# A change to a kernel

A Trainium2 kernel in raw Bass. Each change is traced through the code before it is run; then its result is given, and at the end why.

## The inputs

From the reference program:

~~~python
D_MODEL = 1024
BATCH = 1
SEQ = 1024
DEPTH = 1
DEC_BATCH = 8
DEC_SEQ = 1
PAST_LEN = 4096
PAGE_SIZE = 128
N_GROUPS = 4
W_GRP = D_MODEL // N_GROUPS
HEAD_DIM = 64
H_A = W_GRP // HEAD_DIM
H_C = W_GRP // HEAD_DIM
H_M = 4
HEAD_DIM_M = W_GRP // H_M
G_B = 4
GB_DIM = W_GRP // G_B
CHUNK = 128
QBLK = 128
C_PAIRS = ((128, 1), (512, 4), (2048, 16))
C_WIN = 2048
N_MEM = 256
N_BUCKETS = 32
MAX_DIST = 2048
CONV_W = 3
D_FF = ((8 * D_MODEL // 3 + 127) // 128) * 128
FORGET_BIAS_MEAN = 2.0
EPS = 1e-6
NEG = -1e30
PROJ_WIDTHS = (W_GRP, W_GRP, W_GRP, H_A, W_GRP, W_GRP, W_GRP, W_GRP, W_GRP, W_GRP)
D_IN = sum(PROJ_WIDTHS)
kernel_name = 'hybrid_fox_sgu_dilated_mem_decoder_step'
_drawn_inputs = setup_inputs
def setup_inputs(seed: int = 0) -> dict:
    key = jax.random.key(seed)
    ks = iter(jax.random.split(key, 40))
    def nrm(shape, scale=1.0):
        return scale * jax.random.normal(next(ks), shape, jnp.float32)
    n_pages = PAST_LEN // PAGE_SIZE
    n_used = DEC_BATCH * n_pages
    n_pool = n_used + (n_used + 3) // 4
    cw = min(C_WIN, PAST_LEN)
    page_table = jax.random.permutation(next(ks), n_pool)[:n_used].reshape(DEC_BATCH, n_pages).astype(jnp.int32)
    return {
        'x_prompt': nrm((BATCH, SEQ, D_MODEL)),
        'x_sample': nrm((DEC_BATCH, DEC_SEQ, D_MODEL)),
        'mem_prompt': nrm((BATCH, N_MEM, D_MODEL)),
        'cache_a_k': nrm((DEPTH, n_pool, PAGE_SIZE, H_A, HEAD_DIM)),
        'cache_a_v': nrm((DEPTH, n_pool, PAGE_SIZE, H_A, HEAD_DIM)),
        'cache_a_logf': jax.nn.log_sigmoid(FORGET_BIAS_MEAN + nrm((DEPTH, n_pool, PAGE_SIZE, H_A))),
        'cache_c_k': nrm((DEPTH, DEC_BATCH, cw, H_C, HEAD_DIM)),
        'cache_c_v': nrm((DEPTH, DEC_BATCH, cw, H_C, HEAD_DIM)),
        'cache_mem_k': nrm((DEPTH, DEC_BATCH, N_MEM, H_M, HEAD_DIM_M)),
        'cache_mem_v': nrm((DEPTH, DEC_BATCH, N_MEM, H_M, HEAD_DIM_M)),
        'state_ffn_conv': nrm((DEPTH, DEC_BATCH, CONV_W - 1, 2 * D_FF)),
        'page_table': page_table,
        'norm_mix': 1.0 + nrm((DEPTH, D_MODEL), 0.02),
        'w_in': nrm((DEPTH, D_MODEL, D_IN), D_MODEL ** -0.5),
        'b_forget': FORGET_BIAS_MEAN + nrm((DEPTH, H_A), 0.5),
        'qk_gain': 1.0 + nrm((DEPTH, 6, HEAD_DIM), 0.02),
        'w_spatial': nrm((DEPTH, G_B, CHUNK, CHUNK), CHUNK ** -0.5),
        'b_spatial': 1.0 + nrm((DEPTH, G_B, CHUNK), 0.1),
        'rel_bias': nrm((N_BUCKETS, H_C), 0.1),
        'norm_mem': 1.0 + nrm((DEPTH, D_MODEL), 0.02),
        'w_mem_kv': nrm((DEPTH, D_MODEL, 2 * W_GRP), D_MODEL ** -0.5),
        'norm_out': 1.0 + nrm((DEPTH, D_MODEL), 0.02),
        'w_out': nrm((DEPTH, D_MODEL, D_MODEL), D_MODEL ** -0.5),
        'norm_ffn': 1.0 + nrm((DEPTH, D_MODEL), 0.02),
        'w_up': nrm((DEPTH, D_MODEL, 2 * D_FF), D_MODEL ** -0.5),
        'conv_w': nrm((DEPTH, CONV_W, 2 * D_FF), CONV_W ** -0.5),
        'conv_b': nrm((DEPTH, 2 * D_FF), 0.02),
        'w_down': nrm((DEPTH, D_FF, D_MODEL), D_FF ** -0.5),
    }
def setup_inputs(seed=0):
    import zlib
    import numpy as np
    out = dict(_drawn_inputs(seed))
    spreads = {}
    factors = {'norm_mix': 2.825,
     'norm_mem': 2.837,
     'norm_out': 3.573,
     'norm_ffn': 2.936,
     'conv_b': 5.106}
    for name, (base, spread) in spreads.items():
        noise = np.random.default_rng([zlib.crc32(name.encode()), seed]).standard_normal(out[name].shape)
        drawn = base * np.exp(spread * noise) if base else spread * noise
        out[name] = jnp.asarray(drawn.astype(out[name].dtype))
    for name, factor in factors.items():
        out[name] = (out[name] * factor).astype(out[name].dtype)
    return out
~~~

## The kernel

This version passes the check below. Parts that the changes do not touch are left out, as marked.

~~~python
import math
import numpy as np
import concourse.bass as bass
from concourse import mybir
from concourse.alu_op_type import AluOpType as ALU
from contextlib import ExitStack
P = 128
DM, SEQ, NSAMP, NMEM = 1024, 1024, 8, 256
COLS = NSAMP + SEQ
KC = DM // P
NT = SEQ // P
WG, HD, NH = 256, 64, 4
# ... lines 13 to 22 left out
ATT, DIL, MEMG = 0, 1, 2
# ... lines 24 to 33 left out
def host_constants():
    c = {}
    r = np.arange(P)
    parts = [np.eye(P), np.ones((P, P)), (r[:, None] > r[None, :])]
# ... lines 38 to 44 left out
    parts += [lm, dm.reshape(P, 32), e8.reshape(P, 32), rs.reshape(P, 32)]
    c["ca"] = np.concatenate([np.asarray(p, np.float32) for p in parts], 1)
# ... lines 47 to 71 left out
def build(nc, t):
# ... lines 73 to 77 left out
    with ctx:
# ... lines 79 to 81 left out
        def at(name, shape, dt=f32, off=None):
# ... lines 83 to 87 left out
            assert o + size <= end, (name, o + size - end)
# ... lines 89 to 108 left out
        assert o <= cend, (o, cend)
# ... lines 110 to 118 left out
        assert o <= cur[0]
# ... lines 120 to 139 left out
        oN, o2 = at("oN", [P, NT, DM], f32, o2)
        att0 = o2
        toeC, o2 = at("toeC", [P, 2, SEQ], f32, o2)
        vst, o2 = at("vst", [P, 2, NT, 2, HD + 1], f32, o2)
        nm, o2 = at("nm", [P, 2, 3], f32, o2)
        rc, o2 = at("rc", [P, 2, 2], f32, o2)
# ... lines 146 to 150 left out
        assert o2 == R + 24576 * 2 + 2 * 2048
# ... lines 152 to 155 left out
        pts, o2 = at("pts", [P, 2, NT, P], f32, o2)
# ... lines 157 to 186 left out
        assert o5 <= x2off
# ... lines 188 to 196 left out
        assert o6 <= x2off, (o6, x2off)
        ps = ctx.enter_context(nc.psum_tensor("ps", [P, 8, 512], f32))
# ... lines 199 to 219 left out
        def S(name):
            if name not in sems:
                sems[name] = ctx.enter_context(nc.semaphore(name))
            return sems[name]
# ... lines 224 to 230 left out
        bank = {k: (6 if k[1] == "S" else prompt_no[k] % 4) for k in units}
        WID = [w for _, w in BLK] + [512]
        NORM = {0: (0, 8, 0), 3: (0, 8, 2), 4: (256, 4, 4), 5: (0, 4, 5)}
        COPY = {1: (0, 256), 4: (0, 256), 5: (256, 256)}
# ... lines 235 to 243 left out
        def xwhere(i):
            c0, w = ((516, NMEM), (0, 516), (516, 516))[i // 8]
            return slice(c0, c0 + w), w, i % 8, 1 if i < 8 else 0
# ... lines 247 to 264 left out
        def chunk_turns():
            turns = {u: [] for u in range(-1, NU)}
            for b in range(1, 5):
                for kc in range(KC):
                    turns[UI[(b - 1, kc if kc < 4 else 7)]].append(POS[b] * KC + kc)
# ... lines 270 to 281 left out
        for u_ in range(NU):
            acc_ += k_room[u_]
            while n_ < NKP and acc_ * NKP >= (n_ + 1) * sum(k_room.values()) * 0.999:
                K_AT[u_].append(n_)
                n_ += 1
        assert n_ == NKP
# ... lines 288 to 293 left out
        def load_pages(sp, pool, seq, group, slot, pages=range(4), dst=ring, sem="ring_ld"):
            for j in pages:
                page = sp.value_load(ptab[0:1, bass.ds(seq * PAGES + (group * 4 + j), 1)], min_val=0, max_val=NPOOL - 1)
                sp.dma_start(dst[:, slot, j, :], pool[bass.ds(page, 1)].rearrange("o p c -> p (o c)"))\
                    .then_inc(S(f"{sem}{slot}"), 16)
        def ck_rows(cache, c, b0):
            if c == 0:
                v = cache[0, b0:b0 + 4, 1920:2048]
            elif c == 1:
# ... lines 303 to 307 left out
        cm = [(DIL, c, b0) for b0 in (0, 4) for c in range(3)] + [(MEMG, c, b0) for b0 in (0, 4) for c in range(2)]
        NCM = len(cm)
        def cm_load(sp, dst, i, sem, key):
            g, c, b0 = cm[i]
            if g == DIL:
                src = ck_rows(t["cache_c_" + key], c, b0)
                n = CROWS[c]
            else:
                src = t["cache_mem_" + key][0, b0:b0 + 4, c * P:(c + 1) * P].rearrange("b r h e -> r b (h e)")
                n = P
            sp.dma_start(dst[0:n], src).then_inc(sem, 16)
        HEADS = [(ATT, hh) for hh in range(NH)] + [(MEMG, 0), (MEMG, 2)] + [(DIL, hh) for hh in range(NH)]
        PAIR = [0, 0, 1, 1, 2, 3, 4, 4, 5, 5]
        PAIR_GROUP = [ATT, ATT, MEMG, MEMG, DIL, DIL]
        STEPS = len(HEADS) * NT
        DORD = [4, 5, 6, 7, 0, 1, 2, 3]
        XT = [7, 6, 5, 4, 3, 2, 1, 0, "S"]
        SX = {0: 0, 2: 1, 3: 2, 1: 3}
        OCOL = {ATT: 0, DIL: WG, MEMG: 3 * WG}
        ALTERNATE = [7, 0, 6, 1, 5, 2, 4, 3]
        PREP_TWO = {0: "k0", 2: "k1", 4: "q1", 6: "q0"}
        PREP_MEM = {0: "k0", 3: "q0", 6: "q1"}
        def two(H):
            return HEADS[H][0] != MEMG
        def prep_piece(H, s):
            if H + 1 >= len(HEADS):
                return None
            return (PREP_TWO if two(H + 1) else PREP_MEM).get(s)
        def gcol(H, r0):
            return ssx[r0:r0 + HD, 11 + HEADS[H][0]:12 + HEADS[H][0]]
        def nblk(g):
            return qtile(g) + 1 if two(g // NT) else 4
        def qtile(g):
            H, s = divmod(g, NT)
            return s if not two(H) else ALTERNATE[s] if H + 1 < len(HEADS) else NT - 1 - s
# ... lines 343 to 348 stand in the diff
        NVA = NSAMP * PAGES // 4
        NV = NVA + NCM
        def vset(k):
            if k < NVA:
                return k // 8, k % 8 == 0, k % 8 == 7
            i = k - NVA
            ends = (3, 6, 8, 10)
            n = next(x for x in range(4) if i < ends[x])
            return 8 + n, i in (0, 3, 6, 8), i + 1 == ends[n]
        VA, VM = 28, 40
        M0, C0 = 4 * NT, 6 * NT
        v_step = [4 + k for k in range(VA)] + [M0 + (k - VA) * 16 // (VM - VA) for k in range(VA, VM)] + \
            [C0 + (k - VM) * 25 // (NV - VM) for k in range(VM, NV)]
        for k_ in range(32, NVA):
            v_step[k_] = max(v_step[k_], M0 + 6)
        def v_act(k):
            return 4 <= k < VA
        V_AT = {}
        for k_, g_ in enumerate(v_step):
            V_AT.setdefault(g_, []).append(k_)
        def v_total(k):
            return sum(32 if n < NVA else 16 for n in range(k % 4, k + 1, 4))
        def v_total_sp(k):
            return sum(16 if v_act(n) else 32 for n in range(k % 4, min(k + 1, NVA), 4))
        def v_total_act(k):
            return sum(16 for n in range(k % 4, min(k + 1, NVA), 4) if v_act(n))
        def k_total(n):
            return 64 * (n // 4 + 1) if n < NKA else 64 * (NKA // 4) + 16 * ((n - NKA) // 4 + 1)
        V_PAIR = {}
        for k_ in range(NVA):
            V_PAIR.setdefault(max(v_step[k_ - 4], 3) if k_ >= 4 else 0, []).append(k_)
        SET_END = {}
        for k_ in range(NV):
            if vset(k_)[2]:
                SET_END[v_step[k_]] = SET_END.get(v_step[k_], []) + [(vset(k_)[0], k_)]
        K_STEP = {1 + 2 * i: NKP + i for i in range(NKA - NKP)}
        GMAX = [(0, 0, 16, 7, 256), (0, 16, 32, 1, 0), (1, 0, 32, 1, 0), (2, 0, 32, 1, 0)]
# ... lines 386 to 390 left out
        def _(sp):
# ... lines 392 to 417 left out
            def outputs(k):
# ... lines 419 to 431 left out
                dst = {0: (scr_q[0], o_ka), 1: (o_va,), 3: (scr_q[1], o_kc), 4: (o_vc, scr_q[2]), 5: (o_mk, o_mv)}[b]
                for i, d in enumerate(dst):
                    sp.dma_start(d[r, :], z[:, i * WG:(i + 1) * WG]).then_inc(so, 16)
            def pair(x, hp):
                return x[:, hp * P:(hp + 1) * P].rearrange("(t p) c -> p t c", p=P)
            def qk_load(hp):
                grp, par = PAIR_GROUP[hp], hp % 2
                nk = 2 if grp == MEMG else NT
                qd, kd = (qst0, kst0) if hp == 0 else (qst[:, par], kst[:, par])
                sp.dma_start(qd[:, :, :], pair(scr_q[grp], hp % 2)).then_inc(S(f"qk_ld{par}"), 16)
                sp.dma_start(kd[:, 0:nk, :], pair((o_ka, o_kc, o_mk)[grp], hp % 2)).then_inc(S(f"qk_ld{par}"), 16)
            def toe_load(dst, row, sem):
                r = row + 3 if row else 0
                src = scr_r[r:r + 1, 0:SEQ]
                sp.dma_start(dst, bass.AP(src.tensor, src.offset, [[1, P], [1, SEQ]])).then_inc(S(sem), 16)
# ... lines 447 to 452 left out
            for u, k in enumerate(units):
# ... lines 454 to 487 left out
                if k == (3, 0):
                    sp.wait_ge(S("crow"), 3)
                    for half, parts in ((0, (0, 1)), (1, (2, 2))):
                        for i, part in enumerate(parts):
# ... lines 492 to 494 left out
            def v_load(hp):
                grp, par = PAIR_GROUP[hp], hp % 2
                nk = 2 if grp == MEMG else NT
                for a in range(2):
                    c = (hp % 2) * P + a * HD
                    src = (o_va, o_vc, o_mv)[grp][:, c:c + HD].rearrange("(t p) e -> p t e", p=P)
                    sp.dma_start(vst[:, par, 0:nk, a, 0:HD], src).then_inc(S(f"v_ld{par}"), 16)
# ... lines 502 to 515 left out
            for g in range(STEPS):
# ... lines 517 to 529 left out
                if g == 20:
                    sp.dma_start(oN[:, :, 2 * WG:3 * WG], scr_b.rearrange("(t p) c -> p t c", p=P)).then_inc(S("ob_ld"), 16)
# ... lines 532 to 534 left out
                if s == 0 and H in (2, 3, 4, 6):
                    sp.wait_ge(S("p_tp"), PN[{2: (1, "q0"), 3: (3, "q0"), 4: (4, "q1"), 6: (5, "q1")}[H]])
# ... lines 537 to 549 left out
                if g == 40:
                    for hh in range(2):
                        toe_load(toeC[:, hh, :], 1 + hh, f"toeC_ld{hh}")
# ... lines 553 to 584 left out
            sp.wait_ge(S("s_pv"), STEPS)
# ... lines 586 to 620 left out
        class LoopTargets:
            def __init__(self, eng, last):
                self.eng, self.reg, self.cur, self.base = eng, {}, {}, {}
                self.last = {name: (per, max(per, c)) for name, (per, c) in last.items()}
                for name, (per, c) in self.last.items():
                    self.reg[name] = eng.alloc_register(f"{name}_{len(targets)}")
                    targets.append(name)
                    eng.reg_mov(self.reg[name], c - per)
                    self.cur[name] = c - per
            def wait(self, name, c):
                c += self.base.get(name, 0)
                if c <= self.cur[name]:
                    return
                self.eng.reg_add(self.reg[name], self.reg[name], c - self.cur[name])
                self.cur[name] = c
                self.eng.wait_ge(S("const_ld"), 80)
                self.eng.wait_ge(S(name), self.reg[name])
            def end(self):
                for name, (per, c) in self.last.items():
                    assert self.cur[name] <= c, (name, self.cur[name], c)
# ... lines 641 to 646 left out
            def wait(self, name, c):
                if c > self.cur.get(name, 0):
                    self.cur[name] = c
                    self.eng.wait_ge(S(name), c)
# ... lines 651 to 666 left out
        def ocols(buf, x):
            tt = XT[x]
            c0, r = (0, NSAMP) if tt == "S" else (NSAMP + tt * P, P)
            return buf[:, :, c0:c0 + r].rearrange("p (b k) c -> p b k c", b=2)
# ... lines 671 to 676 left out
        def _(pe):
# ... lines 678 to 688 left out
            def stats(half):
# ... lines 690 to 700 left out
                for x, c0 in cols:
                    m = pe.matmul(ps[:, 7, 288 + x:289 + x], sacx[:, c0:c0 + P], ones[:, 0:1], start=True, stop=True)
# ... lines 703 to 730 left out
            def prep(H, piece):
                hp, i = PAIR[H], int(piece[1])
                src = (qst if piece[0] == "q" else kst)[:, hp % 2]
                bank_ = 3
                if hp == 0:
# ... lines 736 to 738 left out
                T_.wait(f"qk_ld{hp % 2}", 32 * (hp // 2 + 1))
                if H > 0 and (H, piece) != (1, "k0"):
                    T_.wait("p_lo", PN[(H, piece)] - 1)
                nb = 2 if piece == "k0" and not two(H) else 4
# ... lines 743 to 745 left out
            for u, k in enumerate(units):
# ... lines 747 to 759 left out
                elif bank[k] in (2, 3):
                    pe.wait_ge(S("rtab"), 4)
                c0 = 0 if tt == "S" else (516 + tt * P if b == 5 else NSAMP + tt * P)
                for kc in range(KC):
# ... lines 764 to 771 left out
                    lh, ll = hhi[:, kc, c0:c0 + P], hlo[:, kc, c0:c0 + P]
# ... lines 773 to 778 left out
                    elif kc == KC - 1:
# ... lines 780 to 806 left out
            def slot_free(g):
                if g >= 2:
                    T_.wait("s_nm" if two((g - 2) // NT) else "s_exp", g - 1)
            def qk(g):
                H, s = divmod(g, NT)
                W = P * nblk(g)
                if s == 1 and two(H):
                    T_.wait("p_lo", PN[(H, "q0")])
                if s == 4 and not two(H):
                    T_.wait("p_lo", PN[(H, "q1")])
                if s == 0:
                    T_.wait("p_lo", PN[(H, "q1" if two(H) else "q0")])
                    if HEADS[H][0] == ATT:
# ... lines 820 to 824 left out
                if g == 58:
                    T_.wait("mx", 4)
                p, bank_ = H % 2, 2 * (g % 2)
                if two(H):
                    K2 = HD + 2 if HEADS[H][0] == ATT else HD
                    q0 = qtile(g) * P
                    for c in range(0, W, 512):
                        w = min(512, W - c)
                        out = ps[:, bank_ + c // 512, 0:w]
                        pe.matmul(out, qhl[:, p, q0:q0 + P], khh[:, p, c:c + w], start=True, stop=False)
                        i = pe.matmul(out, q1c[0:K2, p, q0:q0 + P], klc[0:K2, p, c:c + w], start=False, stop=True)
                else:
                    q_ = qhl if s < 4 else q1c
                    for a in range(2):
                        q0, c = a * 512 + (s % 4) * P, a * NMEM
                        out = ps[:, bank_, c:c + NMEM]
                        pe.matmul(out, q_[:, p, q0:q0 + P], khh[:, p, c:c + NMEM], start=True, stop=False)
                        i = pe.matmul(out, q_[0:HD, p, q0:q0 + P], klc[0:HD, p, c:c + NMEM], start=False, stop=True)
                i.then_inc(S("s_qk"), 1)
            def tp(g):
                nb = nblk(g)
                T_.wait("s_exp", g + 1)
                T_.wait("s_eva", g)
                for j in range(min(nb, 4)):
                    i = pe.transpose(ps[:, 4, j * P:(j + 1) * P], lg[:, g % 2, j * P:(j + 1) * P], ident)
                i.then_inc(S("s_tpa"), 1)
                if nb > 4:
                    T_.wait("s_evb", big_to[g])
                    for j in range(4, nb):
                        i = pe.transpose(ps[:, 5, (j - 4) * P:(j - 3) * P], lg[:, g % 2, j * P:(j + 1) * P], ident)
                    i.then_inc(S("s_tpb"), 1)
            def pv_(g):
                H, s = divmod(g, NT)
                hp, nb = PAIR[H], nblk(g)
                T_.wait(f"v_ld{hp % 2}", 32 * (hp // 2 + 1))
# ... lines 860 to 873 stand in the diff
                n, first, final = vset(k)
                T_.wait("dve_set", 7)
                T_.wait(f"vr_ld{k % 4}", v_total(k))
                T_.wait(f"vs_ld{k % 4}", v_total_sp(k))
                T_.wait(f"va_ld{k % 4}", v_total_act(k))
                T_.wait("e_act", 1 if k < 32 else 2 if k < NVA else 3 if n < 10 else 4)
                if first:
                    T_.wait("acc_cp", n)
                for q in range(4):
                    if k < NVA:
                        e_, v = sA[:, k // 8, 4 * (k % 8) + q, :], vring[:, k % 4, q, :]
                    else:
                        grp, c, b0 = cm[k - NVA]
                        nk = CROWS[c] if grp == DIL else P
                        e_, v = (sC if grp == DIL else sM)[0:nk, c, b0 + q, :], vring[0:nk, k % 4, q, :]
                    m = pe.matmul(ps[32 * q:32 * q + NH, 7, 0:WG], e_, v, start=first, stop=final)
                m.then_inc(S("v_used"), 1)
            pe.wait_ge(S("dve_z"), len(dve_units))
            pe.wait_ge(S("act_z"), NU)
            pe.wait_ge(S("q_ones"), 1)
            def turn(x):
                tt = XT[x]
                T_.wait("o_scaled", x + 1)
                if x < 2:
# ... lines 898 to 904 stand in the diff
                    T_.wait("o_lo", (1, 2, 3, 5, 6, 8)[x - 3])
                r = NSAMP if tt == "S" else P
                for j in range(KC):
                    src = oS[:, j // 2, (j % 2) * P:(j % 2 + 1) * P] if tt == "S" else oN[:, tt, j * P:(j + 1) * P]
                    m = pe.transpose(OBANK(x, r)[:, j // 4, j % 4, :], src, ident[0:r, 0:r])
                m.then_inc(S("ot_pe"), 1)
            for g in range(STEPS + 3):
                if 0 <= g - 2 < STEPS:
                    tp(g - 2)
                H, s = divmod(g, NT)
                piece = prep_piece(H, s)
                if piece:
                    prep(H + 1, piece)
                if g < STEPS:
                    qk(g)
                mine = V_AT.get(g, ())
                late = [k for k in mine if any(vset(n)[1] for n in mine if n <= k)]
                for k in mine:
                    if k not in late:
                        v_sum(k)
                if g == STEPS - 6:
                    T_.wait("acc_cp", NSET)
                    T_.wait("esum", 3)
                    for x in range(3):
                        for h in range(NH):
                            m = pe.matmul(ps[0:NSAMP, 7, 8 * x + h:8 * x + h + 1], small[:, x, 32 + h:64:NH], ones[:, 0:1],
                                          start=True, stop=True)
                    m.then_inc(S("samp_pe"), 1)
                if 0 <= g - 3 < STEPS:
                    pv_(g - 3)
                for k in late:
                    v_sum(k)
                if g in TURN_MAX:
                    i = TURN_MAX[g]
                    grp, a, b, bank_, c0 = GMAX[i]
                    T_.wait("pm", i + 1)
                    T_.wait("s_nm", g)
                    pe.transpose(ps[0:b - a, bank_, c0:c0 + P], small[:, grp, a:b], ident).then_inc(S("mx_pe"), 1)
                if g in SEND_MAX:
                    i = SEND_MAX[g]
                    grp, a, b, bank_, c0 = GMAX[i]
                    T_.wait("mx", i + 1)
                    T_.wait("s_nm", g)
                    pe.matmul(ps[:, bank_, c0 + P:c0 + P + b - a], mxb[0:b - a, :], ident[0:b - a, 0:b - a], start=True, stop=True)\
                        .then_inc(S("mx_pe"), 1)
                if STEPS - 1 <= g < STEPS + 1:
                    turn(g - STEPS + 1)
# ... lines 952 to 974 left out
            pe.wait_ge(S("s_exp"), STEPS)
# ... lines 976 to 1020 left out
            for k in range(4):
# ... lines 1022 to 1024 left out
                elif k == 1:
# ... lines 1026 to 1058 left out
        def ffn_waits(e, last, G, T_, par):
            def w(name, base, per):
                if G == 0:
                    e.wait_ge(S(name), base - min(per, 4))
                elif T_ is None:
# ... lines 1064 to 1068 left out
        def _(act):
# ... lines 1070 to 1123 left out
            for u, k in enumerate(units):
# ... lines 1125 to 1134 left out
                dst = zdst(k)
                if b in COPY or b == 2:
                    if tt != "S":
                        wait_zo_free(act, k)
                    elif b == 1:
                        act.wait_ge(S("zs_norm"), 1)
                if b in COPY:
                    c0, w = COPY[b]
                    if b == 1 and tt == "S":
                        w = 260
                    m = act.activation(dst[:, c0:c0 + w], z[:, c0:c0 + w], ACT.Copy, scale=rx)
                if b == 2:
                    m = act.activation(dst[:, 0:512], z[:, :], ACT.Gelu_apprx_tanh, scale=rx)
                if b in NORM:
                    c0, nh, _g = NORM[b]
                    if NI[k] >= 2:
                        act.wait_ge(S("ss_dve"), NI[k] - 1)
                    m = act.activation(sq[0:r, NI[k] % 2, 0:nh * HD], z[:, c0:c0 + nh * HD], ACT.Square, scale=rx)
# ... lines 1153 to 1171 left out
            def hi(H, piece):
                T_.wait("p_tp", PN[(H, piece)])
                i, p = int(piece[1]), H % 2
                if not two(H):
# ... lines 1176 to 1196 left out
            def ex(g):
                W = P * nblk(g)
                T_.wait("s_nm", g + 1)
                if not two(g // NT):
                    T_.wait("s_tpa", g - 1)
                if two(g // NT):
# ... lines 1203 to 1208 left out
            def eva(g):
# ... lines 1210 to 1212 left out
                act.activation(pts[:, g % 2, 0:nb, :].rearrange("p b c -> p (b c)"), ps[:, 4, 0:nb * P],
# ... lines 1214 to 1221 left out
                v = sA[:, 4 * half:4 * half + 4].rearrange("p b g h -> p (b g h)")
                act.activation(v, v, ACT.Exp).then_inc(S("e_act"), 1)
            def samp_exp_cm(g, s_):
                T_.wait("sub", 2 + g)
                v = s_[:, :, :, :].rearrange("p c b h -> p (c b h)")
                act.activation(v, v, ACT.Exp).then_inc(S("e_act"), 1)
            def samp_exp_new():
                T_.wait("en_sub", 2)
                for g in range(2):
                    act.activation(small[0:8, g, 136:140], small[0:8, g, 136:140], ACT.Exp).then_inc(S("en_act"), 1)
            sq_no = [0]
            def o_square(x, tt):
                T_.wait("o_sq", sq_no[0])
                act.activation(osqj[:, :], oN[:, tt, x * WG:(x + 1) * WG], ACT.Square,
                               accum_out=sso[:, 8 * SX[x] + tt:8 * SX[x] + tt + 1]).then_inc(S("o_sq"), 1)
                sq_no[0] += 1
            def w_out_hi(d):
                act.wait_ge(S("wo_gain"), d + 1)
                if d >= 2:
                    act.wait_ge(S("out_pe"), d - 1)
                act.activation(wohi[:, d % 2], wost[d % 2][:, :, :], ACT.Copy).then_inc(S("wo_hi"), 1)
            def turn_hi(x):
                r = NSAMP if XT[x] == "S" else P
                act.wait_ge(S("ot_pe"), x + 1)
                act.activation(ocols(hhi, x), OBANK(x, r), ACT.Copy).then_inc(S("o_hi"), 1)
            for piece in FIRST:
                hi(0, piece)
            act.activation(fb[:, 0:1], fb[:, 0:1], ACT.Exp)
            for g in range(STEPS + 4):
                for n, k in SET_END.get(g - 1, ()):
                    set_copy(n, k)
                if 0 <= g - 2 < STEPS:
                    eva(g - 2)
                H, s = divmod(g, NT)
                piece = prep_piece(H, s)
# ... lines 1257 to 1263 stand in the diff
                if g == 73:
                    T_.wait("s_nm", 9 * NT)
                    w_out_hi(0)
                if STEPS <= g < STEPS + 2:
                    turn_hi(g - STEPS)
                for k in V_PAIR.get(g, ()):
                    if v_act(k):
                        T_.wait("v_used", k - 3)
                        load_pages(act, vpool, k // 8, k % 8, k % 4, (3,), vring, "va_ld")
                if g == 3:
                    samp_exp(0)
                if g == 36:
                    samp_exp(1)
                if g == 50:
                    samp_exp_cm(1, sC)
                    samp_exp_new()
                if g == 61:
                    samp_exp_cm(2, sM)
# ... lines 1282 to 1291 stand in the diff
            w_out_hi(1)
            def o_square_sample(g):
                act.wait_ge(S("o_sq"), 32 + g)
                act.activation(osq[0:8, g * WG:(g + 1) * WG], oS[:, g, :], ACT.Square,
                               accum_out=sso[0:8, 32 + g:33 + g]).then_inc(S("o_sq"), 1)
            for x in range(2, 5):
                turn_hi(x)
            act.wait_ge(S("oS"), 4)
            o_square_sample(0)
            o_square_sample(1)
            turn_hi(5)
            o_square_sample(2)
            o_square_sample(3)
            for x in range(6, 9):
                turn_hi(x)
            def up_hi(i, src):
                half, q4 = i // 2, i % 2
                act.activation(uhi[:, half, 4 * q4:4 * q4 + 4, :].rearrange("p k c -> p (k c)"), src, ACT.Copy)\
                    .then_inc(S("f_hi"), 1)
            def square_x2(d):
                act.wait_ge(S("x2_add"), d + 1)
                if d >= 1:
                    act.wait_ge(S("sacc"), d)
                act.activation(sqx[:, :], x2[:, DORD[d], :], ACT.Square).then_inc(S("sqx"), 1)
            for d in range(1, KC):
                if d >= 2:
                    w_out_hi(d)
                square_x2(d - 1)
                if d >= 4:
                    act.wait_ge(S("f0_ld"), 64)
                    up_hi(d - 4, fst0[:, d - 4])
            for n, kc in enumerate(DORD):
                act.wait_ge(S("o_used"), n + 1)
                if n == KC - 1:
                    act.wait_ge(S("x2_add"), KC)
# ... lines 1327 to 1391 left out
        def _(dve):
# ... lines 1393 to 1403 left out
            def tables():
                for s in (0, 2, 4):
                    link(dve.tensor_scalar(gq[:, s, :], gq[:, s, :], QSCALE, None, ALU.mult))
# ... lines 1407 to 1429 left out
            def x_lo(i):
                dve.wait_ge(S("x_hi"), i + 1)
                c, w, kc, g = xwhere(i)
                dve.scalar_tensor_tensor(out=hlo[:, kc, c], in0=xslot(i), scalar=gain[:, g, kc:kc + 1],
                                         in1=hhi[:, kc, c].bitcast(f32), op0=ALU.mult, op1=ALU.subtract)\
# ... lines 1435 to 1444 left out
            def second_half():
# ... lines 1446 to 1452 left out
                link(dve.tensor_tensor_scan(lscan[:, :], lmask[:, :], flat, 0.0, ALU.mult, ALU.add))
                sc = lscan[:, :].rearrange("p (s g) -> p s g", g=PAGES)
                dve.tensor_tensor(lmask[:, :].rearrange("p (s g) -> p s g", g=PAGES),
                                  sc[:, :, PAGES - 1:PAGES].broadcast_to([P, 2 * NH * P // PAGES, PAGES]), sc, ALU.subtract)\
                    .then_inc(S("lsuf"), 1)
                dve.wait_ge(S("rs_row"), 2)
            def k_mul(n):
                kv = ring[:, n % 4]
                dve.tensor_tensor(kv, kv, qb[:, n // 8:n // 8 + 1, :].broadcast_to([P, 4, WG]), ALU.mult).then_inc(S("k_mul"), 1)
# ... lines 1462 to 1466 left out
            def reduce_sq(k):
                c0, nh, g0 = NORM[k[0]]
# ... lines 1469 to 1474 left out
            def finish_norm(k):
                c0, nh, g0 = NORM[k[0]]
                r, i = rows(k), NI[k]
                dst = zdst(k)[:, c0:c0 + nh * HD]
# ... lines 1479 to 1481 left out
                z = zview(k)[:, c0:c0 + nh * HD].rearrange("p (h e) -> p h e", e=HD)
                if k[1] != "S":
                    wait_zo_free(dve, k)
                dve.scalar_tensor_tensor(out=dst.rearrange("p (h e) -> p h e", e=HD), in0=z, scalar=rsx[0:r, xi(k):xi(k) + 1],
                                         in1=rsn[0:r, i % 2, 0:nh].unsqueeze(2).broadcast_to([r, nh, HD]),
                                         op0=ALU.mult, op1=ALU.mult).then_inc(S("dve_z"), 1)
                dve.wait_ge(S("dve_z"), DI[k] + 1)
                gained = [a for a in range(nh // NH) if k[1] == "S" or g0 + a in (1, 3, 5)]
                for a in gained:
                    w = dst[:, a * WG:(a + 1) * WG].rearrange("p (h e) -> p h e", e=HD)
                    m = dve.tensor_tensor(w, w, gq[0:r, g0 + a:g0 + a + 1, :].broadcast_to([r, NH, HD]), ALU.mult)
# ... lines 1493 to 1499 left out
            def forget(k):
# ... lines 1501 to 1507 left out
                dve.scalar_tensor_tensor(out=out, in0=zview(k)[:, WG:WG + NH], scalar=rsx[0:r, xi(k):xi(k) + 1],
                                         in1=pv("bf", r), op0=ALU.mult, op1=ALU.add).then_inc(S("dve_z"), 1)
            def gate(tt):
# ... lines 1511 to 1514 left out
                for g in range(NH):
                    c = slice(g * HD, (g + 1) * HD)
                    m = dve.scalar_tensor_tensor(out=ob[:, tt % 2, c], in0=ps[:, 4 + tt % 2, c],
                                                 scalar=pv("bs")[:, g:g + 1], in1=zo[:, prompt_no[k] % 4, c],
                                                 op0=ALU.add, op1=ALU.mult)
# ... lines 1520 to 1524 left out
            def new_key(g):
# ... lines 1526 to 1528 left out
                link(dve.tensor_tensor(prod8[:, 0, :], zs[:, qo:qo + WG], zs[:, ko:ko + WG], ALU.mult))
# ... lines 1530 to 1537 left out
                link(dve.tensor_tensor(d, sn.unsqueeze(1).broadcast_to([8, 8, NH]),
# ... lines 1539 to 1547 left out
            def column_max(i):
                grp, a, b, bank_, c0 = GMAX[i]
                T_.wait("mx_pe", 2 * i + 1)
                link(dve.tensor_reduce(out=mx[0:b - a], in_=ps[0:b - a, bank_, c0:c0 + P], axis=AX.X, op=ALU.max))
                dve.tensor_scalar(mxb[0:b - a, :], ones[0:b - a, :], mx[0:b - a], None, ALU.mult).then_inc(S("mx"), 1)
            def max_copy(i):
                grp, a, b, bank_, c0 = GMAX[i]
                T_.wait("mx_pe", 2 * i + 2)
                dve.tensor_copy(small[:, grp, 64 + a:64 + b], ps[:, bank_, c0 + P:c0 + P + b - a]).then_inc(S("gmax"), 1)
            def subtract_a(half):
                T_.wait("gmax", half + 1)
                mb = small[:, 0, 64:96].rearrange("p (b h) -> p b h", b=8)
                for b in range(4 * half, 4 * half + 4):
                    i = dve.tensor_tensor(sA[:, b], sA[:, b], mb[:, b:b + 1, :].broadcast_to([P, PAGES, NH]), ALU.subtract)
                i.then_inc(S("sub"), 1)
            def subtract_cm(g):
# ... lines 1564 to 1568 left out
                dve.tensor_tensor(v, v, m.unsqueeze(1).broadcast_to([P, nc_, 32]), ALU.subtract).then_inc(S("sub"), 1)
            def new_weight(g):
                t3 = small[0:8, g, 96:128]
                link(dve.tensor_tensor(t3, small[0:8, g, 64:96], cv("e8", 8), ALU.mult))
# ... lines 1573 to 1591 left out
            for u, k in enumerate(units):
# ... lines 1593 to 1622 left out
                if k == (1, NT - 1):
                    dve.wait_ge(S("dve_z"), DI[k] + 1)
                    dve.scalar_tensor_tensor(out=fb[:, :], in0=fa[:, :], scalar=-1.0, in1=fa[:, :], op0=ALU.mult,
                                             op1=ALU.min).then_inc(S("forget"), 1)
                if k == (2, "S"):
# ... lines 1628 to 1631 left out
                    dve.tensor_tensor_scan(npre[:, :], cv("rs"), lf[:, 0:32], 0.0, ALU.mult, ALU.subtract)\
# ... lines 1633 to 1651 left out
            def lo(H, piece):
                T_.wait("p_hi", PN[(H, piece)])
                i, p = int(piece[1]), H % 2
                if not two(H):
                    for a in range(2):
                        r0 = a * HD
                        if piece[0] == "q":
                            q_, c = q1c if i else qhl, slice(a * 512, (a + 1) * 512)
                            m = dve.scalar_tensor_tensor(out=q_[HD:P, p, c], in0=ps[r0:r0 + HD, 3, 0:512], scalar=gcol(H, r0),
                                                         in1=q_[0:HD, p, c].bitcast(f32), op0=ALU.mult, op1=ALU.subtract)
# ... lines 1662 to 1668 left out
                if piece[0] == "q":
                    m = dve.scalar_tensor_tensor(out=qhl[HD:P, p, c], in0=ps[r0:r0 + HD, 3 if H else FIRST[piece], 0:512],
                                                 scalar=gcol(H, r0), in1=qhl[0:HD, p, c].bitcast(f32),
                                                 op0=ALU.mult, op1=ALU.subtract)
# ... lines 1673 to 1680 left out
            lo(0, "q1")
            lo(0, "q0")
            dve.memset(vst[:, :, :, :, HD:HD + 1].rearrange("p a t h e -> p (a t h) e"), 1.0).then_inc(S("dve_set"), 1)
            dve.memset(sso[:, :], 1.0)
            dve.memset(sC[:, :, :, :], NEG)
            dve.wait_ge(S("p_lo"), 4)
            dve.memset(ps[:, 7, 0:WG], 0.0).then_inc(S("dve_set"), 1)
            dve.wait_ge(S("ob_out0"), 64)
            dve.wait_ge(S("ob_out1"), 64)
            dve.wait_ge(S("crow_dram"), 64)
            def score(g):
                H, s = divmod(g, NT)
                grp, hh = HEADS[H]
                W = P * nblk(g)
                T_.wait("s_qk", g + 1)
                if two(H):
                    if grp == ATT:
                        T_.wait("toeA_ld", 16)
                        bias_ = toeA[:, 0:W][:, ::-1]
                    else:
                        T_.wait(f"toeC_ld{hh % 2}", 16 * (hh // 2 + 1))
                        bias_ = toeC[:, hh % 2, 0:W][:, ::-1]
                    if g >= 2:
                        T_.wait("s_tpa", g - 1)
                        T_.wait("s_tpb", big_to[g - 1])
                    dve.tensor_tensor_reduce(out=lg[:, g % 2, 0:W], in0=SBANK(g % 2)[:, 0:W], in1=bias_, scale=-1.0,
                                             scalar=3.0e38, op0=ALU.add, op1=ALU.min, accum_out=nm[:, g % 2, 0:1])\
                        .then_inc(S("s_nm"), 1)
                else:
                    T_.wait("s_exp", g - 1)
                    dve.tensor_reduce(out=nm[:, g % 2, 1:3], in_=SBANK(g % 2)[:, 0:W].rearrange("p (a c) -> p a c", a=2), axis=AX.X,
                                      op=ALU.max, negate=True).then_inc(S("s_nm"), 1)
            def evb(g):
                nb = nblk(g)
                if nb > 4:
                    T_.wait("s_tpb", big_to[g + 1])
                    T_.wait("s_pv", g - 1)
# ... lines 1718 to 1737 stand in the diff
                kv = ring[0:nk, i % 4]
                T_.wait("qb_ld", 32 if grp == DIL else 48)
                T_.wait(f"ring_ld{i % 4}", k_total(NKA + i))
                link(dve.tensor_tensor(kv, kv, qb[0:nk, b0:b0 + 4, :], ALU.mult))
                dst = (sC if grp == DIL else sM)[0:nk, c, b0:b0 + 4, :]
                dve.tensor_reduce(out=dst, in_=kv.rearrange("p b (h e) -> p (b h) e", e=HD), axis=AX.X, op=ALU.add)\
                    .then_inc(S("k_used"), 1)
            def dil_bias():
                T_.wait("k_used", NKA + 6)
                for c in range(3):
                    nk = CROWS[c]
                    m = dve.tensor_tensor(sC[0:nk, c], sC[0:nk, c], bsamp[0:nk, c:c + 1, :].broadcast_to([nk, 8, NH]),
                                          ALU.add)
                link(m)
            def w_out(d):
                dve.wait_ge(S(f"wo_ld{d % 2}"), 16 * (d // 2 + 1))
                g = gain[:, 2, :].unsqueeze(2).broadcast_to([P, KC, P])
                dve.tensor_tensor(wost[d % 2][:, :, :], wost[d % 2][:, :, :], g, ALU.mult).then_inc(S("wo_gain"), 1)
            def w_out_lo(d):
                dve.wait_ge(S("wo_hi"), d + 1)
                dve.tensor_tensor(wolo[:, d % 2], wost[d % 2][:, :, :], wohi[:, d % 2].bitcast(f32), ALU.subtract)\
                    .then_inc(S("wo_split"), 1)
            def scale_early(tt):
                T_.wait("rs_o", 2)
                dve.tensor_scalar(oN[:, tt, 0:WG], oN[:, tt, 0:WG], rso[:, tt:tt + 1], None, ALU.mult)
                v = oN[:, tt, 2 * WG:4 * WG].rearrange("p (g c) -> p g c", g=2)
                dve.tensor_tensor(v, v, rso[:, 8 + tt:24 + tt:8].unsqueeze(2).broadcast_to([P, 2, WG]), ALU.mult)
            def scale_last(x):
                tt = XT[x]
                T_.wait("rs_o", 3 if x < 2 else 4 if x < 5 else 5)
                dve.tensor_scalar(oN[:, tt, WG:2 * WG], oN[:, tt, WG:2 * WG], rso[:, 24 + tt:25 + tt], None, ALU.mult)\
                    .then_inc(S("o_scaled"), 1)
            u_, v_ = zs[:, BLK[2][0]:BLK[2][0] + WG], zs[:, BLK[2][0] + WG:BLK[2][0] + 2 * WG]
            def by_head(ap):
                return ap.rearrange("p (h e) -> p h e", e=HD)
            def bc(ap):
                return ap.unsqueeze(2).broadcast_to([8, NH, HD])
            def sample_gate():
                link(dve.tensor_tensor(by_head(prod8[:, 1, :]), by_head(v_), bc(pv("w00", 8)), ALU.mult))
                link(dve.tensor_tensor(by_head(prod8[:, 1, :]), by_head(prod8[:, 1, :]), bc(pv("b0", 8)), ALU.add))
                dve.tensor_tensor(oS[:, 2, :], prod8[:, 1, :], u_, ALU.mult).then_inc(S("oS"), 1)
                dve.wait_ge(S("oS"), 1)
            def sample_out(g):
# ... lines 1781 to 1790 left out
                if g < 2:
                    link(dve.tensor_tensor(dd, den, en, ALU.add))
                    link(dve.reciprocal(rd, dd))
                    link(dve.tensor_tensor(by_head(prod8[:, 0, :]), by_head(vv), bc(en), ALU.mult))
                    link(dve.tensor_tensor(prod8[:, 0, :], prod8[:, 0, :], acc, ALU.add))
                    dve.tensor_tensor(by_head(oS[:, pos, :]), by_head(prod8[:, 0, :]), bc(rd), ALU.mult)\
                        .then_inc(S("oS"), 1)
                    dve.wait_ge(S("oS"), g + 2)
                else:
                    link(dve.reciprocal(rd, den))
                    dve.tensor_tensor(by_head(oS[:, pos, :]), by_head(acc), bc(rd), ALU.mult).then_inc(S("oS"), 1)
# ... lines 1802 to 1805 left out
            for g in range(STEPS + 3):
                H, s = divmod(g, NT)
                if 0 <= g - 2 < STEPS:
                    evb(g - 2)
                if g < STEPS:
# ... lines 1811 to 1862 left out
                if g == STEPS - 3:
# ... lines 1864 to 1869 left out
                if g == STEPS - 2:
                    for x in range(2):
                        scale_last(x)
                if STEPS < g:
                    turn_lo(g - STEPS - 1)
            for x in range(2, 5):
                scale_last(x)
            dve.wait_ge(S("s_nm"), STEPS)
            dve.wait_ge(S("s_pv"), STEPS)
# ... lines 1879 to 1890 left out
            dve.tensor_tensor(oS[:, :, :], oS[:, :, :], rso[0:8, 32:36].unsqueeze(2).broadcast_to([8, 4, WG]), ALU.mult)\
# ... lines 1892 to 1930 left out
            for n, kc in enumerate(DORD):
# ... lines 1932 to 1934 left out
                dve.scalar_tensor_tensor(out=hlo[:, kc, :], in0=x2[:, kc, :], scalar=gain[:, 3, kc:kc + 1],
                                         in1=hhi[:, kc, :].bitcast(f32), op0=ALU.mult, op1=ALU.subtract)\
                    .then_inc(S("h2_split"), 1)
            add_sq(KC - 1)
            def bt(a):
                return a.unsqueeze(2).broadcast_to([P, 2 * FT, NSAMP])
            tmp = u10[:, :, 10:18]
            dve.wait_ge(S("x2_ldb"), 80)
            link(dve.tensor_tensor(sbase[:, :, :], stT[:, :, 0, :], bt(conv[:, 0, :]), ALU.mult))
            link(dve.tensor_tensor(tmp, stT[:, :, 1, :], bt(conv[:, 1, :]), ALU.mult))
# ... lines 1945 to 1948 left out
            link(dve.reciprocal(rstd_bc[:, :], rstd_bc[:, :]))
# ... lines 1950 to 1953 left out
            def unit(w, G, k, ft, between=None):
# ... lines 1955 to 1958 left out
                dve.tensor_tensor(c3(uu[:, :]), U3(k % 2), c3(rstd_bc[:, :]), ALU.mult).then_inc(S("f_free"), 1)
                w("f_free", 4 + k + 1, 12)
                dve.tensor_copy(u10[:, ft, 0:2], uu[:, COLS - 2:COLS].unsqueeze(1))
                dve.tensor_copy(u10[:, ft, 2:10], uu[:, 0:NSAMP].unsqueeze(1))
                dve.scalar_tensor_tensor(out=cb[:, 0:NSAMP], in0=uu[:, 0:NSAMP], scalar=conv[:, 2, ft],
                                         in1=sbase[:, ft, :].rearrange("p o b -> p (o b)"), op0=ALU.mult, op1=ALU.add)\
# ... lines 1965 to 1970 left out
                dve.scalar_tensor_tensor(out=pc, in0=uu[:, NSAMP - 1:COLS - 1], scalar=conv[:, 1, ft], in1=pc,
                                         op0=ALU.mult, op1=ALU.add).then_inc(S("tap1"), 1)
# ... lines 1973 to 1975 left out
                dve.scalar_tensor_tensor(out=pc, in0=uu[:, NSAMP - 2:COLS - 2], scalar=conv[:, 0, ft], in1=pc,
                                         op0=ALU.mult, op1=ALU.add).then_inc(S("tap2"), 1)
            def gated(w, j, gp, between=None):
                w("silu", 2 + j + 1, 2)
                w("tap2", 4 + 2 * j + 2, 4)
                dve.tensor_tensor(convA[:, :], convA[:, :], convG[:, :], ALU.mult).then_inc(S("cmul"), 1)
# ... lines 1982 to 1994 left out
            def group(w, G, gp, downs, ups):
# ... lines 1996 to 2011 left out
                if downs:
                    for d in range(3, KC):
# ... lines 2014 to 2017 left out
                        elif not ups and d in (3, 4):
# ... lines 2019 to 2038 left out
        def _(pool):
            pool.memset(nhalf[:, :], -0.5).then_inc(S("pool_chain"), 1)
            chain = [1]
            def inverse_rms(out, src, width, done, value):
                r = src.shape[0]
                n = src.shape[1]
                pool.tensor_scalar(out, src, 1.0 / width, EPS, ALU.mult, ALU.add).then_inc(S("pool_chain"), 1)
# ... lines 2046 to 2114 left out
def kernel(x_prompt, x_sample, mem_prompt, cache_a_k, cache_a_v, cache_a_logf, cache_c_k, cache_c_v,
# ... lines 2116 to 2126 left out
    wide = lambda v: np.broadcast_to(a(v).reshape(1, -1), (P, a(v).size))
# ... lines 2128 to 2170 left out
~~~

## The check

Each version is built for the chip and then run in the instruction-level simulator with its race detector on. The run must end, and the outputs must be finite and agree with the reference within bounds. A version can fail by a data race, a semaphore race, a deadlock, NaN or inf, wrong values, a read of memory that it has not written, or a refusal by the build. The simulator fills memory that was never written with NaN and refuses most reads of bytes that still belong to an earlier tile.

## Change 1, to the kernel above

~~~diff
--- before.py
+++ after.py
@@ -343,6 +343,16 @@
         big_to = [0]
         for g_ in range(STEPS):
             big_to.append(big_to[-1] + (nblk(g_) > 4))
+        o_group = []
+        for g_ in range(STEPS):
+            paired = two(g_ // NT) and g_ // NT + 1 < len(HEADS)
+            o_group.append(o_group[-1] if paired and g_ % 2 else o_group[-1] + 1 if g_ else 0)
+        def o_done(n):
+            return o_group[n - 1] + 1 if n else 0
+        def o_last(g):
+            return g + 1 == STEPS or o_group[g + 1] != o_group[g]
+        def o_cols(g):
+            return 2 * (HD + 1) * (o_group[g] % 3) + ((HD + 1) if g and o_group[g - 1] == o_group[g] else 0)
         FIRST = {"k0": 4, "k1": 5, "q1": 6, "q0": 7}
         prep_list = [(H, p) for H in range(len(HEADS)) for p in ((PREP_TWO if two(H) else PREP_MEM).values() if H else FIRST)]
         PN = {k: i + 1 for i, k in enumerate(prep_list)}
@@ -860,14 +870,15 @@
                 T_.wait("dve_set", 7)
                 T_.wait("s_eva", g + 1)
                 T_.wait("s_evb", big_to[g + 1])
-                T_.wait("s_o", g)
+                T_.wait("s_o", max(0, o_group[g] - 2))
+                c = o_cols(g)
                 for j in range(nb):
                     if two(H):
-                        i = pe.matmul(ps[:, 6, 0:HD + 1], pts[:, g % 2, j, :], vst[:, hp % 2, j, H % 2, :],
+                        i = pe.matmul(ps[:, 6, c:c + HD + 1], pts[:, g % 2, j, :], vst[:, hp % 2, j, H % 2, :],
                                       start=(j == 0), stop=(j == nb - 1))
                     else:
                         a, m = divmod(j, 2)
-                        i = pe.matmul(ps[:, 6, a * (HD + 1):(a + 1) * (HD + 1)], pts[:, g % 2, j, :], vst[:, hp % 2, m, a, :],
+                        i = pe.matmul(ps[:, 6, c + a * (HD + 1):c + (a + 1) * (HD + 1)], pts[:, g % 2, j, :], vst[:, hp % 2, m, a, :],
                                       start=(m == 0), stop=(m == 1))
                 i.then_inc(S("s_pv"), 1)
             def v_sum(k):
@@ -898,7 +909,7 @@
                     T_.wait("s_nm", STEPS - 1 + x)
                 if x == 2:
                     T_.wait("den_cp", 1)
-                    T_.wait("s_o", STEPS)
+                    T_.wait("s_o", o_done(STEPS))
                 if x == 4:
                     T_.wait("s_eva", STEPS)
                 if x > 2:
@@ -1257,7 +1268,7 @@
                 if piece:
                     hi(H + 1, piece)
                 if g >= STEPS - 4:
-                    T_.wait("s_o", g - 3)
+                    T_.wait("s_o", o_done(g - 3))
                     o_square(1, qtile(g - 4))
                 if g < STEPS:
                     ex(g)
@@ -1282,10 +1293,10 @@
                 if 36 <= g < 52:
                     T_.wait("ob_ld", 16)
                     T_.wait("dve_set", 7)
-                    T_.wait("s_o", 4 * NT)
+                    T_.wait("s_o", o_done(4 * NT))
                     o_square((0, 2)[(g - 36) // 8], (g - 36) % 8)
                 if 52 <= g < 60:
-                    T_.wait("s_o", 6 * NT)
+                    T_.wait("s_o", o_done(6 * NT))
                     o_square(3, g - 52)
             act.wait_ge(S("acc_st"), 64)
             act.wait_ge(S("s_pv"), STEPS)
@@ -1718,20 +1729,27 @@
                     dve.tensor_copy(pts[:, g % 2, 4:nb, :].rearrange("p b c -> p (b c)"),
                                     ps[:, 5, 0:(nb - 4) * P]).then_inc(S("s_evb"), 1)
             def out(g):
+                if not o_last(g):
+                    return
                 grp, hh = HEADS[g // NT]
                 T_.wait("s_pv", g + 1)
-                col = OCOL[grp] + hh * HD
-                if two(g // NT):
-                    dve.reciprocal(rc[:, g % 2, 0:1], ps[:, 6, HD:HD + 1]).then_inc(S("s_rc"), 1)
-                    T_.wait("s_rc", g + 1)
-                    dve.tensor_scalar(oN[:, qtile(g), col:col + HD], ps[:, 6, 0:HD], rc[:, g % 2, 0:1],
-                                      None, ALU.mult).then_inc(S("s_o"), 1)
+                n, col = o_group[g], OCOL[grp] + hh * HD
+                mine = [m for m in range(max(0, g - 1), g + 1) if o_group[m] == n]
+                c0, parts = o_cols(mine[0]), 1 if two(g // NT) and len(mine) == 1 else 2
+                z = ps[:, 6, c0:c0 + parts * (HD + 1)].rearrange("p (a e) -> p a e", a=parts)
+                r = rc[:, n % 2, 0:parts]
+                dve.reciprocal(r.unsqueeze(2), z[:, :, HD:HD + 1]).then_inc(S("s_rc"), 1)
+                T_.wait("s_rc", n + 1)
+                if not two(g // NT):
+                    dst = oN[:, qtile(g), col:col + 2 * HD].rearrange("p (a e) -> p a e", a=2)
+                elif parts == 1:
+                    dst = oN[:, qtile(g):qtile(g) + 1, col:col + HD]
                 else:
-                    z = ps[:, 6, 0:2 * (HD + 1)].rearrange("p (a e) -> p a e", a=2)
-                    dve.reciprocal(rc[:, g % 2, :].unsqueeze(2), z[:, :, HD:HD + 1]).then_inc(S("s_rc"), 1)
-                    T_.wait("s_rc", g + 1)
-                    dve.tensor_tensor(oN[:, qtile(g), col:col + 2 * HD].rearrange("p (a e) -> p a e", a=2), z[:, :, 0:HD],
-                                      rc[:, g % 2, :].unsqueeze(2).broadcast_to([P, 2, HD]), ALU.mult).then_inc(S("s_o"), 1)
+                    q0, q1 = qtile(mine[0]), qtile(mine[1])
+                    dst = oN[:, max(q0, q1):(min(q0, q1) - 1 if min(q0, q1) else None):min(q0, q1) - max(q0, q1), col:col + HD]
+                    assert q0 > q1
+                dve.tensor_tensor(dst, z[:, :, 0:HD], r.unsqueeze(2).broadcast_to([P, parts, HD]), ALU.mult)\
+                    .then_inc(S("s_o"), 1)
             def cm_dot(i):
                 grp, c, b0 = cm[i]
                 nk = CROWS[c] if grp == DIL else P
~~~

### Trace

1. Hunks in order.
 - Tables: `o_group`, `o_done`, `o_last`, `o_cols`. They number output groups and give columns in PSUM bank 6.
 - `pv_`: the wait on `s_o` becomes `max(0, o_group[g] - 2)`, and the matmul outputs move to column `c` of bank 6.
 - `turn`, x == 2: waits `o_done(STEPS)`.
 - ACT, late `o_square`: waits `o_done(g - 3)`.
 - ACT, `o_square` at 36..59: waits `o_done(4 * NT)` and `o_done(6 * NT)`.
 - DVE `out`: returns on the first step of a pair, then does one reciprocal and one multiply per group. It touches bank 6, `rc`, `oN`, `s_rc` and `s_o`.

2. Group numbers. STEPS = 80 and there are ten heads. Heads 0..3 and 6..8 are paired, because `two(...)` holds and they are not the last head. Heads 4, 5 and 9 are single. At `g_` = 0 the inner conditional gives 0, and `o_group[-1]` is not evaluated on the empty list. Steps 0..31 give groups 0..15, steps 32..47 give 16..31, steps 48..71 give 32..43 and steps 72..79 give 44..51. The total of `s_o` is 52. Step 32 is even and step 48 is even, so no pair straddles a head.

3. Columns. Each group takes at most 130 columns at 0, 130 or 260, so the last slot ends at 390 of the bank's 512. Step 0 has c = 0 and step 1 has c = 65. Step 2 has 130, step 6 (group 3) has 0 again, and step 79 (group 51) has 0. A memory step uses c and c + 65. Every matmul stays within one bank, so the bounds hold.

4. Does a slot get overwritten before it is read? Group n reuses the slot of group n-3, and `T_.wait("s_o", max(0, o_group[g] - 2))` asks for n-2 increments, which includes group n-3. For step 6, n = 3 and the wait is 1, so group 0 is finished. The byte-level reuse is closed.

5. Does `start=True` damage another group? The Trainium skill's PSUM page says the first matmul clears written-bits over the whole bank in its quadrants, but not the data. Step 1's start clears the bits of step 0's finished sum, and nothing adds to that sum again. In memory steps the a = 0 group ends before a = 1 starts. No sum is lost.

6. Can the pairing deadlock? For group 0, DVE returns on step 0 and on step 1 waits for `s_pv` = 2. PE's `pv_(0)` and `pv_(1)` ask for `s_o` 0. At step 6 PE asks only for group 0, which depends on steps 0 and 1. `evb(g)` waits `s_pv` g-1, which is unchanged. At the end `o_done(80)` = 52 is reachable. No cycle appears in the printed lines; the call site of `out` is among those left out.

7. ACT consumers. At g = 36, `o_done(32)` = 16 covers all attention heads. At g = 52, `o_done(48)` = 32 covers both memory heads. At g = 76, `o_done(73)` = 45 covers group 44, which is step 72 and the tile squared by `qtile(72)`. At g = 83 the wait is 52 for step 79. These counts close.

8. `out` operands. For steps 0 and 1, qtile is 7 and 0, and the slice is `7:None:-7`, giving tiles 7 and 0. For steps 2 and 3 it is `6:0:-5`, giving 6 and 1. For steps 6 and 7 it is `4:2:-1`, giving 4 and 3. Part 0 is the even step with the larger tile, which matches column c0. The assertion q0 > q1 holds. The step of -7 tiles is -7168 elements, and reversed views already appear as `[::-1]`. Only one tensor input of the multiply lies in PSUM, and its output is in SBUF, so the operands suit VectorE. `s_rc` reaches n + 1 before the multiply, so the reciprocal is visible. `rc[:, n % 2]` has two columns, which suits parts 1 and 2.

9. The remaining question is about the bank rather than bytes: what orders DVE's read of bank 6 with PE's next write of bank 6? Before the change `T_.wait("s_o", g)` made every `pv_(g)` follow `out(g-1)`, so the two engines alternated on the bank. That wait is now two groups weaker. Take step 2 (group 1, columns 130..194). `pv_(1)` posts `s_pv` = 2, and DVE then runs the reciprocal and multiply of group 0, reading `ps[:, 6, 0:130]`. PE reaches `pv_(2)` with `s_o` target `max(0, 1 - 2)` = 0, which asks for nothing.

10. Do other waits restore the order? Before `pv_(2)` PE passes `tp(3)`, which waits `s_exp` = 4 and `s_eva` = 3, then `qk(5)`, whose `slot_free` waits `s_nm` = 4 (score of step 3). `pv_(2)` itself waits `s_eva` = 3 and `s_evb` = `big_to[3]`. `s_exp` and `s_eva` come from ACT, and ACT waits on `s_nm` and the transposes there, not on `s_o`. None of these signals is posted by `out(1)`. DVE's loop runs `evb(g - 2)` and the score in each trip; `out(1)` needs `s_pv` = 2, posted by PE at its trip 4, while `evb(2)` opens DVE's trip 4. The exact place of `out` is not printed, so this step takes another case.

11. Take the single steps of the last head, where small tiles have no `s_evb`. For g = 78, `o_group` = 50 and the wait is 48, meaning step 75 is done. `out(77)` may still read columns 260..324 (group 49, slot 1 is 130..194 by 49 % 3 = 1) while `pv_(78)` writes group 50 at 260..324. `qtile(78)` = 1, so nblk = 2 and `big_to` has not moved since step 75. PE goes from `pv_(77)` at trip 80 to `pv_(78)` at trip 81; between them stand no `tp`, because 79 is the last step, and no `qk`. `turn(1)` stands at trip 80 after `pv_(77)`, with `o_scaled` 2, from `scale_last` at DVE trip 78, and `s_nm` 80. `s_eva` = 79 is ACT's. `out(77)` cannot start before `s_pv` = 78, and no printed wait between the two depends on it.

12. Correction to step 11's columns: group 49 is at 130..194 and group 50 at 260..324, so the bytes are disjoint. The bank and all four quadrants are the same. The Trainium skill's PSUM page states that a TensorE write and a VectorE read of one bank and quadrant at once collide, even at disjoint columns, and that the hardware does not arbitrate. The column split therefore does not protect the read.

13. Does the surrounding code keep engines apart per bank? Scores alternate between bank pairs 0/1 and 2/3, the transposes in banks 4 and 5 wait `s_eva` and `s_evb`, and bank 7 sums wait `e_act`, which follows `gmax`. In these parts each bank is handed over in full. Bank 6 is the place where the change drops the handover.

14. Weighing. Slot reuse, counts, slices and written-bits close. What stays open is PE writing bank 6 under DVE's read of bank 6, with no semaphore between them in steps such as 77 and 78. The forecast is a PSUM bank conflict. The doubt is whether the detector judges by bank or only by bytes, since by bytes everything closes.

Verdict before the run: it fails with a data race (chance of passing: 35 in 100).

### Result

The version failed with a data race.

~~~text
PsumBankConflict: PSUM bank conflict (core 0): PE WRITE(ps) and the earlier DVE READ(ps) both use PSUM bank 6, partitions 0-31, and nothing orders them: the earlier instruction is DVE instruction #356 and engine PE is only synchronized with DVE instructions through #352.
Prior Instruction I-14216 : DVE Reciprocal wait:S[s_pv]>=2 out=[dt.float32@rc_99_set:[[4, 128], [1, 2]]] in=[dt.float32@ps_set+3136:[[4096, 128], [65, 2]]]  update:S[s_rc]++1
Current Instruction I-6186 :  PE Matmult wait:S[s_evb]>=2 out=[dt.float32@ps_set+3202:[[4096, 128], [1, 65]]] in=[dt.float32@vst_97_set:[[2080, 128], [1, 65]], dt.float32@pts_109_set:[[2048, 128], [1, 128]]] start_tensor_calc=True stop_tensor_calc=False tile_size=(128, 128) tile_position=(0, 0) 
~~~

## Trying a fix

Step 9 found it. DVE #356 is group 0's reciprocal, after `s_pv` 2, at 3136 (bank 6, column 64); the PE write at 3202 is `pv_(2)`, column 130. PE knows DVE only through #352. `pv_` must wait for every earlier group, `o_group[g]`, not `o_group[g] - 2`.

~~~diff
--- before.py
+++ after.py
@@ -871,5 +871,5 @@
                 T_.wait("s_eva", g + 1)
                 T_.wait("s_evb", big_to[g + 1])
-                T_.wait("s_o", max(0, o_group[g] - 2))
+                T_.wait("s_o", o_group[g])
                 c = o_cols(g)
                 for j in range(nb):
~~~

`s_o` reaches `o_group[g]` only after the multiply of the preceding group, so each new group's matmuls follow every earlier bank 6 read. Both steps of a pair share one target, so pairing survives. Deadlock is unlikely: the wait never needs more than `out(g - 1)`, which the original `s_o` target of `g` required too. The main risk is a later fault that the early stop hid, perhaps in left-out waits. Chance of passing: 87 in 100.

The patched version passed the check.

The run confirms that the patched version passes the check (it was not run on a chip). The patch cures the fault: PE enters bank 6 only after every earlier group's multiply, and one reciprocal and one multiply still serve each pair. It gives up the overlap of a new group's matmuls with earlier groups' reads. The three slots in `o_cols` stay, though this order no longer needs them.

## Why change 1 failed

The rule comes from the message and the Trainium skill's PSUM page: a TensorE write and a VectorE read of one bank and quadrant must be ordered, whatever columns they touch.

In the passing kernel, `T_.wait("s_o", g)` put `out(g-1)` before every `pv_(g)`.

By the skill page, on a chip the run would report an error, and the read could return wrong values, when the accesses coincide (not run).

The trace in hindsight. The forecast was right. Step 9 decided it: it describes exactly the reported pair. Step 12 supplied the bank rule.

Step 11 is false twice. "columns 260..324 (group 49": group 49 is at 130..194, as step 12 corrects. "between them stand no `tp`": `tp(79)` runs at trip 81, before `pv_(78)`. It waits for `s_exp` 80 and `s_eva` 79; ACT's printed waits behind those reach only `s_o` 48, so they do not order group 49, and the conclusion survives on the printed lines.

Step 10 left its case because the call of `out` is not printed; the message confirms that case. The doubt in step 14, bank or bytes, is settled: the detector judges by bank.

To carry over. When a change spreads outputs over column slots of one PSUM bank and relaxes the wait that handed the bank over, check that every TensorE write is still ordered, before or after, against each of the other engine's accesses to the same quadrants of that bank, since disjoint columns do not separate them.
